# A change to a kernel

A Trainium2 kernel in Tile for eight cores. Each change is traced through the code before it is run; then its result is given, and at the end why.

## The inputs

From the reference program:

~~~python
D_MODEL = 1024
BATCH = 1
SEQ = 512
DEPTH = 2
HEAD_DIM = 64
ROPE_THETA = 10000.0
NORM_EPS = 1e-6
PLE_DIM = 256
BLOCK = 128
A_HEADS = 8
IDX_HEADS = 8
IDX_DIM = 64
TOPK_MAX = 256
B_HEADS = 8
B_KV_HEADS = 2
B_WINDOW = 128
C_HEADS = 8
C_PATTERNS = ((128, 1), (512, 4), (2048, 16))
D_HEADS = 4
D_QK_DIM = 64
D_V_DIM = 128
A_WIDTH = A_HEADS * HEAD_DIM
B_WIDTH = B_HEADS * HEAD_DIM
C_WIDTH = C_HEADS * HEAD_DIM
D_WIDTH = D_HEADS * D_V_DIM
EVEN_SPLITS = (A_WIDTH, HEAD_DIM, HEAD_DIM, IDX_HEADS * IDX_DIM, IDX_DIM, IDX_HEADS, A_WIDTH,
               B_WIDTH, B_KV_HEADS * HEAD_DIM, B_KV_HEADS * HEAD_DIM, B_WIDTH)
ODD_SPLITS = (C_WIDTH, C_WIDTH, C_WIDTH, C_WIDTH,
              D_HEADS * 2 * D_QK_DIM, D_HEADS * 2 * D_QK_DIM, D_WIDTH, D_WIDTH)
kernel_name = 'hybrid_dsa_swa_dilated_diff_trunk'
~~~

The reference program's inputs, by name, type and shape, before any split over the cores:

~~~text
x: bfloat16 [1, 512, 1024]
p: bfloat16 [2, 1, 512, 256]
norm_gain: bfloat16 [2, 1024]
w_in_even: bfloat16 [1, 1024, 3016]
w_out_even: bfloat16 [1, 1024, 1024]
a_q_gain: bfloat16 [1, 64]
a_k_gain: bfloat16 [1, 64]
idx_k_gain: bfloat16 [1, 64]
b_q_gain: bfloat16 [1, 64]
b_k_gain: bfloat16 [1, 64]
b_sinks: bfloat16 [1, 8]
w_in_odd: bfloat16 [1, 1024, 4096]
w_out_odd: bfloat16 [1, 1024, 1024]
c_q_gain: bfloat16 [1, 64]
c_k_gain: bfloat16 [1, 64]
d_q_gain: bfloat16 [1, 64]
d_k_gain: bfloat16 [1, 64]
d_lambda_q1: bfloat16 [1, 64]
d_lambda_k1: bfloat16 [1, 64]
d_lambda_q2: bfloat16 [1, 64]
d_lambda_k2: bfloat16 [1, 64]
d_subln_gain: bfloat16 [1, 128]
ple_norm_gain: bfloat16 [2, 1024]
w_ple_gate: bfloat16 [2, 1024, 1024]
w_ple_proj: bfloat16 [2, 256, 1024]
~~~

## The kernel

This version passes the check below. Parts that the changes do not touch are left out, as marked.

~~~python
import math
import numpy as np
import concourse.bass as bass
from concourse import mybir
NCORE = 8
SEQ = 512
TOK = 64
EPS = 1e-6
NEG = -1e30
NIT = 9
WARM_TOPK = 2
LAMBDA_INIT = 0.8 - 0.6 * math.exp(-0.3)
# ... lines 13 to 24 left out
def _core_tables():
    cos, sin = _rope_tables()
    small = np.zeros((NCORE, 128, 133 + NIT), np.float32)
# ... lines 28 to 44 left out
def _shared_tables():
    cos, sin = _rope_tables()
    bias = np.zeros((128, 1024), np.float32)
# ... lines 48 to 65 left out
def kernel(tc, ins, outs):
    nc = tc.nc
    F32, BF, H = mybir.dt.float32, mybir.dt.bfloat16, mybir.dt.float16
    ACT = mybir.ActivationFunctionType
    OP = mybir.AluOpType
    X = mybir.AxisListType.X
    V, S, G, T = nc.vector, nc.scalar, nc.gpsimd, nc.tensor
    groups = [list(range(NCORE))]
    pid_sp = nc.sync.partition_id()
# ... lines 75 to 84 left out
        np.concatenate([ident_np, fold_np, np.ones((128, 128), np.float32)], 1), name="c_misc"
# ... lines 86 to 90 left out
    with es:
        es.enter_context(tc.manual_schedule())
        cp = es.enter_context(tc.sbuf_pool(name="const", bufs=1))
        wp = es.enter_context(tc.sbuf_pool(name="work", bufs=2))
        pz = es.enter_context(tc.psum_pool(name="pz", bufs=2))
# ... lines 96 to 98 left out
        def ct(shape, dt, name, tag=None):
            return cp.tile(shape, dt, name=name, tag=tag or name)
        banks = [po.tile([128, 2, 256], F32, name=f"bank{i}") for i in range(2)]
        turn = [0]
# ... lines 103 to 109 stand in the diff
        xv = ins["x"][0]
        nc.sync.dma_start(out=xt[0:64, :], in_=xv)
# ... lines 112 to 119 stand in the diff
                eng.dma_start(out=g6[:, i, :], in_=ins[nm][0].partition_broadcast(128))
        we = ins["w_in_even"][0].rearrange("(c p) n -> p c n", p=128)
        def wload(ap, n, name, tag=None):
            t = ct([128, ap.shape[1], n], BF, name, tag)
# ... lines 124 to 128 left out
        nc.sync.dma_start(out=xt[64:128, :], in_=xv)
        gload(nc.scalar, [(1, "a_k_gain"), (2, "idx_k_gain"), (4, "b_k_gain")])
        small = ct([128, 133 + NIT], F32, "small")
        nc.sync.dma_start(out=small[:], in_=small_d[bass.ds(pid_sp * 128, 128), :])
        wiq = wload(we[:, :, 640:1152], 512, "wiq")
# ... lines 134 to 136 left out
        nc.sync.dma_start(out=big[:], in_=big_d[bass.ds(pid_sp * 128, 128), :])
        gload(nc.sync, [(0, "a_q_gain"), (3, "b_q_gain")])
        sink = ct([128, 8], BF, "sink")
        nc.sync.dma_start(out=sink[:], in_=ins["b_sinks"][0].partition_broadcast(128))
        wbq = wload(we[:, :, 1736:2248], 512, "wbq")
        lamv = ct([128, 4, 64], BF, "lamv")
        subg = ct([128, 1], BF, "subg")
        pin = ct([64, 2, 256], BF, "pin")
        waq = ct([128, 8, 512], BF, "waq")
        wgt = ct([128, 8, 2, 512], BF, "wgt")
# ... lines 147 to 153 stand in the diff
        def wg_load(i):
            wgate[i] = wload(ins["w_ple_gate"][i].rearrange("(c p) n -> p c n", p=128), 1024, f"wg{i}", ("wg0", "woe")[i])
        def wp_load(i):
            wproj[i] = wload(ins["w_ple_proj"][i].rearrange("(c p) n -> p c n", p=128), 1024, f"wp{i}", ("wp0", "w2")[i])
        def loads_b():
            nc.sync.dma_start(out=waq[:], in_=we[:, :, 0:512])
            nc.sync.dma_start(out=wgt[:, :, 1, :], in_=we[:, :, 2504:3016])
            nc.sync.dma_start(out=wgt[:, :, 0, :], in_=we[:, :, 1224:1736])
            nc.sync.dma_start(out=pin[:], in_=ins["p"].rearrange("d b t n -> t (d b) n"))
            nc.sync.dma_start(out=rope1[:].rearrange("p a t d -> p (a t d)"), in_=rope_d[:])
            gload(nc.sync, [(5, "c_q_gain"), (6, "d_q_gain"), (7, "c_k_gain"), (8, "d_k_gain")])
            later["woe"] = wload(ins["w_out_even"][0].rearrange("(c p) n -> p c n", p=128), 1024, "woe")
            wg_load(0)
            wp_load(0)
# ... lines 168 to 176 stand in the diff
            later["wdg"] = wload(wod[:, :, 3584:4096], 512, "wdg", "wbq")
            wp_load(1)
            later["woo"] = wload(ins["w_out_odd"][0].rearrange("(c p) n -> p c n", p=128), 1024, "woo", "wgt")
        epsc = ct([128, 1], F32, "epsc")
        G.memset(epsc[:], EPS)
        onesb = ct([128, 128], BF, "onesb")
        G.memset(onesb[:], 1.0)
        vb = ct([64, 10, 128], H, "vb")
# ... lines 185 to 190 stand in the diff
        fold = misc[:, 128:256]
        ones32 = misc[:, 256:384]
        def warm(n, rhs, dst):
            for _ in range(n):
                T.matmul(dst, lhsT=identh[0 : rhs.shape[0], :] if rhs.dtype == H else identb[0 : rhs.shape[0], :], rhs=rhs, start=True, stop=True)
        def rsqrt(out, v, scale=1.0, bias=None, newton=False):
            ln = wp.tile(list(out.shape), F32, name="ln", tag="ln%d" % out.shape[1])
            S.activation(ln[:], v, ACT.Ln, scale=scale, bias=0.0 if bias is None else bias)
            S.activation(out, ln[:], ACT.Exp, scale=-0.5)
            if newton:
                V.scalar_tensor_tensor(ln[:], out, -0.5, out, OP.mult, OP.mult)
                V.tensor_tensor(ln[:], ln[:], v, OP.mult)
                V.scalar_tensor_tensor(out, ln[:], 1.5, out, OP.add, OP.mult)
        def bc(ap, n):
            return ap.unsqueeze(1).to_broadcast([ap.shape[0], n, ap.shape[1]])
        ptx = pt.tile([128, 8, 64], BF, name="ptx", tag="pt")
        for c in range(8):
            T.transpose(ptx[:, c, :], xt[0:64, c * 128 : (c + 1) * 128], identb[0:64, 0:64])
# ... lines 209 to 215 stand in the diff
        V.tensor_copy(gT[:].rearrange("p a c -> p (a c)"), ptg[:])
        xg = wp.tile([128, 8, 64], F32, name="xg", tag="f512", bufs=1)
        hhi = ct([128, 8, 64], H, "hhi")
        hlo = ct([128, 8, 64], H, "hlo")
        V.tensor_tensor(xg[:], ptx[:], gT[:, 0, :].unsqueeze(2).to_broadcast([128, 8, 64]), OP.mult)
        V.tensor_copy(hhi[:], xg[:])
        V.tensor_tensor(hlo[:], xg[:], hhi[:], OP.subtract)
        sqj = wp.tile([128, 1024], BF, name="sqj", tag="P")
        ssx = ct([128, 1], F32, "ssx")
        S.activation(sqj[:], xt[:], ACT.Square, accum_out=ssx[:])
        ms = ct([128, 1], F32, "ms")
        V.tensor_scalar(ms[:], ssx[:], 1.0 / 1024, EPS, OP.mult, OP.add)
        ep = ct([128, 1], F32, "ep")
        V.tensor_scalar(ep[:], ms[:], EPS, None, OP.mult)
# ... lines 230 to 234 left out
        G.tensor_copy(tk[0][0:64, 0, :], g6[0:64, 1, :])
        G.tensor_copy(tk[0][64:128, 0, :], g6[64:128, 2, :])
        G.tensor_copy(tk[0][:, 1, :], g6[:, 4, :])
        G.tensor_tensor(tk[1][:, :, 0:32], bc(sinr[:, 0:32], 2), tk[0][:, :, 32:64], OP.mult)
        G.tensor_tensor(tk[1][:, :, 32:64], bc(sinr[:, 32:64], 2), tk[0][:, :, 0:32], OP.mult)
        G.tensor_tensor(tk[0][:], tk[0][:], bc(cosr, 2), OP.mult)
        hl = (hhi, hlo)
        def proj(out_fn, rhs_fn):
            for c in range(8):
                for i in range(2):
                    for hf in range(2):
                        T.matmul(
                            out_fn(hf),
                            lhsT=hl[i][:, c, :],
                            rhs=rhs_fn(hf, c),
# ... lines 250 to 261 stand in the diff
            E.tensor_tensor(t1, z, cg, OP.mult)
            E.tensor_tensor(t2[:, :, 0:32], z[:, :, 32:64], sg[:, :, 0:32], OP.mult)
            E.tensor_tensor(t2[:, :, 32:64], z[:, :, 0:32], sg[:, :, 32:64], OP.mult)
            E.tensor_tensor(t1, t1, t2[:], OP.add)
        def qtrans(q, name):
            qT = ct([128, 2, 4, 128], H, name + "T")
            for f in range(2):
                tp = pt.tile([128, 4, 128], H, name="tpq", tag="pt")
                for j in range(4):
                    T.transpose(tp[:, j, :], q[:, j, f * 64 : f * 64 + 128], identh[:])
                (S.copy if f else V.tensor_copy)(qT[:, f], tp[:])
            return qT
        zk = pz.tile([128, 512], F32, name="zk", tag="z")
        proj(lambda hf: zk[hf * 64 : hf * 64 + 64, 0:64], lambda hf, c: (wik if hf else wkv)[:, c, 0:64])
        proj(
# ... lines 277 to 281 left out
        for off, n, w, wo in ((0, 64, wkv, 64), (64, 128, w2, 128)):
# ... lines 283 to 293 left out
        V.tensor_reduce(ssk[:], sqk[:], X, OP.add)
        V.tensor_scalar(ssk[:], ssk[:], 1.0 / 64, ep[:], OP.mult, OP.add)
        rsk = wp.tile([128, 2], F32, name="rsk", tag="rsk", bufs=1)
        lnk = wp.tile([128, 2], F32, name="lnk", tag="lnk", bufs=1)
        S.activation(lnk[:], ssk[:], ACT.Ln)
        S.activation(rsk[:], lnk[:], ACT.Exp, scale=-0.5)
        V.tensor_tensor(t2k[:, :, 0:32], zk3[:, :, 32:64], tk[1][:, :, 0:32], OP.mult)
        V.tensor_tensor(t2k[:, :, 32:64], zk3[:, :, 0:32], tk[1][:, :, 32:64], OP.mult)
        V.tensor_tensor(t1k[:], t1k[:], t2k[:], OP.add)
        V.scalar_tensor_tensor(lnk[:], rsk[:], -0.5, rsk[:], OP.mult, OP.mult)
        V.tensor_tensor(lnk[:], lnk[:], ssk[:], OP.mult)
        V.scalar_tensor_tensor(rsk[:], lnk[:], 1.5, rsk[:], OP.add, OP.mult)
        V.tensor_tensor(t1k[:], t1k[:], rsk[:].unsqueeze(2).to_broadcast([128, 2, 64]), OP.mult)
        kq = wp.tile([128, 2, 128], H, name="kq", tag="kq", bufs=1)
        V.tensor_copy(kq[:, :, 0:64], t1k[:])
# ... lines 309 to 318 stand in the diff
        kdst = kTa[:, 2:10].rearrange("p r a t -> p r (a t)")
        with tc.collective(replica_groups=groups, shared_outs=[va[:], vb[:, 2:10], kdst], sems=3) as cc:
            r1, r2, r3 = cc.sems
# ... lines 322 to 324 left out
            G.tensor_copy(waq[0:1, 0, 0:1], kTo[0:1, 0:1])
# ... lines 326 to 329 left out
        t1i = wp.tile([128, 4, 64], F32, name="t1i", tag="t1")
        rope_to(V, t1i[:], ziq, bc(cosr, 4), bc(sinr, 4), 4)
        iqh = wp.tile([128, 4, 192], H, name="iqh", tag="qhl")
# ... lines 333 to 340 stand in the diff
            S.copy(zs_[:], z)
            sq = wp.tile([128, 4, 64], F32, name="sq" + name, tag="sq")
            S.activation(sq[:], z, ACT.Square)
            return zs_, sq
        def q_stat(sq, name):
            ss = wp.tile([128, 4], F32, name="ss", tag="ss")
            V.tensor_reduce(ss[:], sq[:], X, OP.add)
            rs = ct([128, 4], F32, "rs" + name)
            rsqrt(rs[:], ss[:], scale=1.0 / 64, bias=ep[:])
            return rs
        def q_tab(gi, name):
            tb = ct([128, 64], F32, name + "c"), ct([128, 64], F32, name + "s")
            G.tensor_tensor(tb[0][:], cosr, g6[:, gi, :], OP.mult)
            G.tensor_tensor(tb[1][:, 0:32], sinr[:, 0:32], g6[:, gi, 32:64], OP.mult)
            G.tensor_tensor(tb[1][:, 32:64], sinr[:, 32:64], g6[:, gi, 0:32], OP.mult)
            return tb
        def q_rope(zs_, tb, rs):
            t1 = wp.tile([128, 4, 64], F32, name="t1q", tag="t1")
            rope_to(G, t1[:], zs_[:], bc(tb[0][:], 4), bc(tb[1][:], 4), 4)
            G.tensor_tensor(t1[:], t1[:], rs[:].unsqueeze(2).to_broadcast([128, 4, 64]), OP.mult)
            return t1
        def q_hl(t1, name):
            q = wp.tile([128, 4, 192], H, name=name + "h", tag="qhl")
            S.copy(q[:, :, 0:64], t1[:])
            S.copy(q[:, :, 128:192], t1[:])
# ... lines 366 to 378 stand in the diff
                T.matmul(sc[:], lhsT=iqT[:, f, j, :], rhs=ikA, start=(f == 0), stop=(f == 1))
# ... lines 380 to 399 stand in the diff
        G.tensor_tensor(mxs[:], small[:, 133 : 133 + NIT], mx[:].to_broadcast([128, NIT]), OP.mult)
        def sigmoid(out, z, scale=1.0, E=V):
            E.tensor_scalar(z, z, -40.0 / scale, None, OP.max)
            S.activation(out, z, ACT.Exp, scale=-scale)
            S.activation(out, out, ACT.Ln, bias=1.0)
            S.activation(out, out, ACT.Exp, scale=-1.0)
        def gate_mm(w, rhs):
            zg = oh("zg")
            for j in range(4):
# ... lines 409 to 417 stand in the diff
        def silu_b(zz, zc, name, tag=None):
            sg = ct([128, 4, 64], F32, name, tag)
            S.activation(sg[:], zc[:], ACT.Exp, scale=-1.0)
            S.activation(sg[:], sg[:], ACT.Ln, bias=1.0)
            S.activation(sg[:], sg[:], ACT.Exp, scale=-1.0)
            G.tensor_tensor(sg[:], sg[:], zz[:], OP.mult)
            return sg
        def softmax_rows(sp, bias, n, init, perm=None, tg=""):
            sm = wp.tile([128, n], F32, name="sm", tag="sm" + tg)
            m = wp.tile([128, 1], F32, name="m", tag="m")
            V.tensor_tensor_reduce(sm[:], sp, bias, 0.125, init, OP.add, OP.max, m[:])
            nm = wp.tile([128, 1], F32, name="nm", tag="nm")
            V.tensor_scalar(nm[:], m[:], -1.0, None, OP.mult)
            P = wp.tile([128, n], H, name="P", tag="P" + tg)
# ... lines 432 to 442 left out
        st = {}
        def b_scores(j):
            sc = ps.tile([128, 512], F32, name="scb", tag="s")
            for f in range(2):
                T.matmul(sc[:, 0:192], lhsT=st["bqT"][:, f, j, :], rhs=st["kw"][:, :, j // 2, :], start=(f == 0), stop=(f == 1))
            st["sc", j] = sc
        def b_max(j):
            st["sm", j] = softmax_rows(st["sc", j][:, 0:192], big[:, 512:704], 192, sinkf[:, j : j + 1])
        def b_exp(j):
            softmax_exp(st["sm", j])
            st["es", j] = wp.tile([128, 1], F32, name="es_", tag="es_")
            S.activation(st["es", j][:], sinkf[:, j : j + 1], ACT.Exp, bias=st["sm", j][1][:])
        def b_scale(j):
            den = st["sm", j][3]
            V.tensor_tensor(den[:], den[:], st["es", j][:], OP.add)
            scale_rows(st["sm", j][2], den)
        def b_tr(j):
            tp = pt.tile([64, 3, 128], H, name="tpb", tag="pt")
            for s in range(3):
                T.transpose(tp[:, s, :], st["sm", j][2][:, s * 64 : s * 64 + 64], identh[:])
            st["tp", j] = tp
        def b_cp(j):
            st["PT", j] = wp.tile([64, 3, 128], H, name="PTb", tag="PTb")
            S.copy(st["PT", j][:], st["tp", j][:])
        def b_pv(j):
            for hf in range(2):
                for s in range(3):
                    T.matmul(
                        st["oB"][hf * 64 : hf * 64 + 64, j, :],
                        lhsT=st["vw"][:, s, (j // 2) * 64 : (j // 2) * 64 + 64],
                        rhs=st["PT", j][:, s, hf * 64 : hf * 64 + 64],
                        start=(s == 0),
                        stop=(s == 2),
                    )
# ... lines 477 to 492 stand in the diff
                tp = pt.tile([128, 4, 128], H, name="tpq", tag="pt")
                for j in range(4):
                    T.transpose(tp[:, j, :], q[:, j, f * 64 : f * 64 + 128], identh[:])
                st[name, f] = tp
        def qtr_cp(name):
            V.tensor_copy(st[name][:, 0], st[name, 0][:])
            S.copy(st[name][:, 1], st[name, 1][:])
        sinkf = ct([128, 4], F32, "sinkf")
        for hf in range(2):
            G.tensor_copy(
                sinkf[hf * 64 : hf * 64 + 64, :],
                sink[hf * 64 : hf * 64 + 64, :].rearrange("p (j e) -> p e j", e=2)[:, hf],
# ... lines 505 to 561 stand in the diff
            u1 = wp.tile([128, 1], BF, name="u1", tag="u1")
            S.activation(junk2[:], zs[:], ACT.Sign, scale=-1.0, bias=md[:, 1:2], accum_out=ca[:])
# ... lines 564 to 581 stand in the diff
        V.scalar_tensor_tensor(lo[:], mx[:], -5e-7, md[:, 2:3], OP.mult, OP.add)
        mlo = ct([128, 512], BF, "mlo")
        mhi = ct([128, 512], BF, "mhi")
        need = ct([128, 1], F32, "need")
# ... lines 586 to 601 stand in the diff
        aqT = st["aqT"]
        oA = oh("oA")
        perm = ("p (r j i) -> p j r i", "p (j r i) -> p j r i", dict(r=8, j=4))
        def a_scores(j):
            sc = ps.tile([128, 512], F32, name="sca", tag="s")
            for f in range(2):
                T.matmul(sc[:], lhsT=aqT[:, f, j, :], rhs=akA, start=(f == 0), stop=(f == 1))
            return sc
        def a_tr(P):
            tp = pt.tile([128, 4, 128], H, name="tpa", tag="pt")
            for s in range(4):
                T.transpose(tp[:, s, :], P[:, s * 128 : s * 128 + 128], identh[:])
            return tp
        def a_cp(j, tp):
            PT = wp.tile([128, 4, 128], H, name="PT", tag="PT")
# ... lines 617 to 650 left out
        b_scale(2)
        t2_ = a_tr(m2[2])
        a_pv(1, p1)
        b_max(3)
        b_exp(3)
        p2 = a_cp(2, t2_)
        b_tr(2)
# ... lines 658 to 660 left out
        b_scale(3)
        b_cp(2)
        p3 = a_cp(3, t3_)
# ... lines 664 to 694 stand in the diff
            for c in range(8):
                T.matmul(pss[:], lhsT=onesb[:], rhs=sqs[c // 4][:, c % 4, :], start=(c == 0), stop=(c == 7))
            return pss
        def mm4(w, rhs, nk, h, name, k0=0, o=None):
            o = oh(name)
            for n in range(4):
                for kc in range(nk):
                    nn = h * 4 + n
                    T.matmul(o[:, n, :], lhsT=w[:, kc, nn * 128 : (nn + 1) * 128], rhs=rhs(kc), start=(kc == 0), stop=(kc == nk - 1))
            return o
        def square_half(src, name):
            sq = wp.tile([128, 4, 64], BF, name=name, tag="sqh")
            S.activation(sq[:], src, ACT.Square)
            return sq
        def post(i, xin, yt, wo, name, x2):
# ... lines 710 to 713 left out
            for h in range(2):
                V.tensor_tensor(x1[:, HALF[h], :], os_[h][:], xin[:, HALF[h], :], OP.add)
                sqs.append(square_half(x1[:, HALF[h], :], name + "sq"))
                V.scalar_tensor_tensor(
                    hg[:, HALF[h], :], x1[:, HALF[h], :], 1.0 / 32,
                    gT[:, 2 + i, HALF[h]].unsqueeze(2).to_broadcast([128, 4, 64]), OP.mult, OP.mult,
# ... lines 720 to 723 left out
            rsqrt(r[:], pss[:], scale=1.0 / 1024, bias=epsc[:])
            zgs = [mm4(wgate[i], lambda kc: hg[:, kc, :], 8, h, name + "z") for h in range(2)]
            zr = [None, None]
            th = [None, None]
            for h in range(2):
                zr[h] = wp.tile([128, 4, 64], F32, name="zr", tag="zz")
# ... lines 730 to 741 stand in the diff
                yield h
        x2 = ct([128, 8, 64], F32, "x2")
        h1 = ct([128, 8, 64], H, "h1")
        sq2 = []
        for h in post(0, xT[:], yT, later["woe"], "l0", x2[:]):
            V.tensor_tensor(h1[:, HALF[h], :], x2[:, HALF[h], :], gT[:, 1, HALF[h]].unsqueeze(2).to_broadcast([128, 4, 64]), OP.mult)
# ... lines 748 to 750 left out
        V.tensor_scalar(v1[:], pss1[:], 1.0 / 1024, EPS, OP.mult, OP.add)
        hA = ct([128, 8, 512], H, "hA", "wiq")
        vrow = ct([16, 8, 64], F32, "vrow")
        hd = [hA[:, HALF[h], :].rearrange("p c (r t) -> p c r t", r=8) for h in range(2)]
# ... lines 755 to 762 left out
        wg_load(1)
        r1 = ct([128, 64], F32, "r1")
        rsqrt(r1[:], v1[:])
# ... lines 766 to 773 stand in the diff
            V.tensor_tensor_reduce(lj[:], lamv[:, 2 * i, :], lamv[:, 2 * i + 1, :], 1.0, 0.0, OP.mult, OP.add, ls[:, i : i + 1])
        le = ct([128, 2], F32, "le")
        S.activation(le[:], ls[:], ACT.Exp)
        nlam = ct([128, 1], F32, "nlam")
# ... lines 778 to 790 stand in the diff
        for t in range(4):
            T.matmul(pv1[:, t : t + 1], lhsT=vr2[:, t * 128 : t * 128 + 128], rhs=ones32[0:1, 0:1], start=True, stop=True)
        vcol = ct([128, 4], F32, "vcol")
        V.tensor_copy(vcol[:], pv1[:])
        ep1 = ct([128, 4], F32, "ep1")
# ... lines 796 to 808 stand in the diff
            zq = z1[t][:, 0:256].rearrange("p (s d) -> p s d", d=64)
            sq = wp.tile([128, 4, 64], F32, name="sq1", tag="sq")
            S.activation(sq[:], zq, ACT.Square)
            t1 = wp.tile([128, 4, 64], F32, name="t1", tag="t1")
            t2 = wp.tile([128, 4, 64], F32, name="t2", tag="t2")
            V.tensor_tensor(t1[:], zq, t1c[:, t], OP.mult)
            ss = wp.tile([128, 4], F32, name="ss", tag="ss")
            V.tensor_reduce(ss[:], sq[:], X, OP.add)
            rs = wp.tile([128, 4], F32, name="rs", tag="rs")
            rsqrt(rs[:], ss[:], scale=1.0 / 64, bias=ep1[:, t : t + 1])
# ... lines 819 to 827 stand in the diff
            qk = wp.tile([128, 4, 64], H, name="qk", tag="qk")
            V.tensor_tensor(qk[:], t1[:], rs[:].unsqueeze(2).to_broadcast([128, 4, 64]), OP.mult)
            tp = pt.tile([128, 2, 128], H, name="tp1", tag="pt")
            for s in range(2):
                T.transpose(tp[:, s, :], qk[:, 2 * s : 2 * s + 2, :].rearrange("p a d -> p (a d)"), identh[:])
            V.tensor_copy(qT1[:, t, :], tp[:, 0, :])
            S.copy(kT1[:, t, :], tp[:, 1, :])
        ast = {}
        def at_scores(t, hd_):
            n = (t + 1) * 128
            sc = ps.tile([128, 512], F32, name="sc1", tag="s")
            T.matmul(
                sc[:, 0:n],
                lhsT=qT1[hd_ * 64 : hd_ * 64 + 64, t, :],
# ... lines 842 to 845 left out
            ast["sc", t, hd_] = sc
        def at_soft(t, hd_):
            n = (t + 1) * 128
            b0 = hd_ * 512 + 512 - n
            ast["sm", t, hd_] = softmax_rows(ast["sc", t, hd_][:, 0:n], bias1[:, b0 : b0 + n], n, -3e38, tg="A")
            softmax_exp(ast["sm", t, hd_])
        def at_scale(t, hd_):
            sm_ = ast["sm", t, hd_]
            scale_rows(sm_[2], sm_[3])
            tp = pt.tile([128, 4, 128], H, name="tpp", tag="pt")
            for s in range(t + 1):
                T.transpose(tp[:, s, :], sm_[2][:, s * 128 : (s + 1) * 128], identh[:])
            ast["tp", t, hd_] = tp
        def at_cp(t, hd_):
# ... lines 860 to 876 stand in the diff
        at_soft(0, 0)
        at_soft(0, 1)
        n_front(2)
        zmm(3)
# ... lines 881 to 886 left out
        n_back(2)
# ... lines 888 to 913 left out
        at_scale(3, 0)
        at_cp(3, 0)
        at_scale(3, 1)
# ... lines 917 to 922 stand in the diff
        with tc.collective(replica_groups=groups, shared_outs=[a2o], sems=1) as cc:
            (recv,) = cc.sems
            cc.remote_dma_broadcast_einops(a2o, a2i, remote_sem=recv, rearrange="R p S f -> S p R f")
            cc.wait_inc(recv, 16, acquire=[a2o])
        y1 = ct([128, 8, 64], H, "y1", "yT")
        rc = a2r[:].rearrange("p (j e) a t -> p e a j t", e=2)
        od = wp.tile([128, 4, 64], F32, name="od", tag="t1")
        V.scalar_tensor_tensor(od[:], rc[:, 1, 1], nlam[:], rc[:, 0, 1], OP.mult, OP.add)
        sqd = wp.tile([128, 4, 64], BF, name="sqd", tag="sqh")
        S.activation(sqd[:], od[:], ACT.Square)
        pd = ps.tile([128, 256], F32, name="pd", tag="s")
        T.matmul(pd[:], lhsT=onesb[:], rhs=sqd[:].rearrange("p h t -> p (h t)"), start=True, stop=True)
        oc = wp.tile([128, 4, 64], F32, name="oc", tag="t2")
        V.tensor_tensor(oc[:], rc[:, 0, 0], rc[:, 1, 0], OP.add)
# ... lines 937 to 958 left out
~~~

## The check

Each version is built for the chip and then run in the instruction-level simulator with its race detector on. The run must end, and the outputs must be finite and agree with the reference within bounds. A version can fail by a data race, a semaphore race, a deadlock, NaN or inf, wrong values, a read of memory that it has not written, or a refusal by the build. The simulator fills memory that was never written with NaN and refuses most reads of bytes that still belong to an earlier tile. Tile gives a tile its slot at its first write; tiles of one tag take their slots in the order in which the code first writes them, while other ready work may be reordered; a deadlock over slots is found when the kernel is built.

## Change 1, to the kernel above

~~~diff
--- before.py
+++ after.py
@@ -103,7 +103,7 @@
         def oh(name, shape=(128, 4, 64)):
             i = turn[0] % 4
             turn[0] += 1
-            ap = banks[i // 2][0 : shape[0], i % 2, 0 : int(np.prod(shape[1:]))]
+            ap = banks[i % 2][0 : shape[0], i // 2, 0 : int(np.prod(shape[1:]))]
             return ap.rearrange("p (a b) -> p a b", b=shape[2]) if len(shape) == 3 else ap
         S.preload_act_table_set("natural_log_exp_and_others")
         xt = ct([128, 1024], BF, "xt")
@@ -112,8 +112,8 @@
         identb = ct([128, 128], BF, "identb")
         nc.scalar.dma_start(out=identb[:], in_=identb_d[:])
         gains = ct([32, 128], BF, "gains")
-        nc.scalar.dma_start(out=gains[0:16, :], in_=ins["norm_gain"].rearrange("d (c p) -> (d c) p", p=128))
-        nc.scalar.dma_start(out=gains[16:32, :], in_=ins["ple_norm_gain"].rearrange("d (c p) -> (d c) p", p=128))
+        nc.sync.dma_start(out=gains[0:16, :], in_=ins["norm_gain"].rearrange("d (c p) -> (d c) p", p=128))
+        nc.sync.dma_start(out=gains[16:32, :], in_=ins["ple_norm_gain"].rearrange("d (c p) -> (d c) p", p=128))
         g6 = ct([128, 11, 64], BF, "g6")
         def gload(eng, lst):
             for i, nm in lst:
@@ -147,7 +147,7 @@
         wgate = [None, None]
         wproj = [None, None]
         wod = ins["w_in_odd"][0].rearrange("(c p) n -> p c n", p=128)
-        w5 = ct([128, 8, 448], BF, "w5")
+        w5 = ct([128, 8, 512], BF, "w5")
         bias1 = ct([128, 1024], F32, "bias1")
         rope1 = ct([128, 2, 4, 64], F32, "rope1")
         later = {}
@@ -168,9 +168,13 @@
             for i, nm in enumerate(["d_lambda_q1", "d_lambda_k1", "d_lambda_q2", "d_lambda_k2"]):
                 nc.sync.dma_start(out=lamv[:, i, :], in_=ins[nm][0].partition_broadcast(128))
             nc.sync.dma_start(out=subg[:], in_=ins["d_subln_gain"][0].unsqueeze(1))
-            for i, off in enumerate([0, 2048, 512, 2560, 1024]):
+            for i, off in enumerate([0, 2048, 512, 2560]):
                 nc.sync.dma_start(out=w5[:, :, i * 64 : i * 64 + 64], in_=wod[:, :, bass.ds(pid_sp * 64 + off, 64)])
-            nc.sync.dma_start(out=w5[:, :, 320:448], in_=wod[:, :, bass.ds((pid_sp // 2) * 128 + 3072, 128)])
+            nc.sync.dma_start(
+                out=w5[:, :, bass.ds((pid_sp % 2) * 64 + 256, 64)],
+                in_=wod[:, :, bass.ds(pid_sp * 64 + 1024, 64)],
+            )
+            nc.sync.dma_start(out=w5[:, :, 384:512], in_=wod[:, :, bass.ds((pid_sp // 2) * 128 + 3072, 128)])
             nc.sync.dma_start(out=bias1[:], in_=bias_d[:])
         def loads_c():
             later["wcg"] = wload(wod[:, :, 1536:2048], 512, "wcg", "waq")
@@ -185,6 +189,7 @@
         kTa = ct([128, 10, 4, 64], H, "kTa")
         G.memset(vb[:, 0:2], 0.0)
         G.memset(kTa[:, 0:2], 0.0)
+        G.memset(w5[:, :, 256:384], 0.0)
         identh = ct([128, 128], H, "identh")
         V.tensor_copy(identh[:], identb[:])
         foldb = ct([128, 128], BF, "foldb")
@@ -209,7 +214,7 @@
         ptg = pt.tile([128, 32], BF, name="ptg", tag="pt")
         T.transpose(ptg[:], gains[:], identb[0:32, 0:32])
         scr = ps.tile([128, 512], F32, name="scr", tag="s")
-        warm(9, xt[0:64, 0:512], scr[:])
+        warm(5, identb[:].unsqueeze(1).to_broadcast([128, 4, 128]), scr[:])
         xT = ct([128, 8, 64], F32, "xT")
         S.copy(xT[:], ptx[:])
         gT = ct([128, 4, 8], F32, "gT")
@@ -250,12 +255,18 @@
                             start=(c == 0 and i == 0),
                             stop=(c == 7 and i == 1),
                         )
-        def qproj(w, name):
-            z = pz.tile([128, 512], F32, name="z" + name, tag="z")
-            proj(
-                lambda hf: z[hf * 64 : hf * 64 + 64, 0:256],
-                lambda hf, c: w[:, c, 0:512].rearrange("p (j e d) -> p e j d", e=2, d=64)[:, hf],
-            )
+        def qpart(z, w, c0, c1):
+            for c in range(c0, c1):
+                for i in range(2):
+                    for hf in range(2):
+                        T.matmul(
+                            z[hf * 64 : hf * 64 + 64, 0:256],
+                            lhsT=hl[i][:, c, :],
+                            rhs=w[:, c, :].rearrange("p (j e d) -> p e j d", e=2, d=64)[:, hf],
+                            start=(c == 0 and i == 0),
+                            stop=(c == 7 and i == 1),
+                        )
+        def heads(z):
             return z[:, 0:256].rearrange("p (s d) -> p s d", d=64)
         def rope_to(E, t1, z, cg, sg, nh):
             t2 = wp.tile([128, nh, 64], F32, name="t2", tag="t2")
@@ -309,10 +320,13 @@
         V.tensor_tensor(kq[:, :, 64:128], t1k[:], kq[:, :, 0:64], OP.subtract)
         vo = ct([64, 192], H, "vo")
         S.activation(vo[:], zv[0:64, 0:192], ACT.Copy, scale=rx[0:64, :])
-        ziq = qproj(wiq, "iq")
+        ziqt = pz.tile([128, 512], F32, name="ziq", tag="z")
+        qpart(ziqt, wiq, 0, 5)
         ptk = pt.tile([128, 2, 128], H, name="ptk", tag="pt")
         for s in range(2):
             T.transpose(ptk[:, s, :], kq[:, s, :], identh[:])
+        qpart(ziqt, wiq, 5, 8)
+        ziq = heads(ziqt)
         kTo = ct([128, 256], H, "kTo")
         V.tensor_copy(kTo[:], ptk[:].rearrange("p s t -> p (s t)"))
         va = ct([128, 4, 64], H, "va")
@@ -333,8 +347,9 @@
         V.tensor_copy(iqh[:, :, 0:64], t1i[:])
         S.copy(iqh[:, :, 128:192], t1i[:])
         V.tensor_tensor(iqh[:, :, 64:128], t1i[:], iqh[:, :, 0:64], OP.subtract)
-        zbq = qproj(wbq, "bq")
-        iqT = qtrans(iqh, "iq")
+        zbqt = pz.tile([128, 512], F32, name="zbq", tag="z")
+        qpart(zbqt, wbq, 0, 8)
+        zbq = heads(zbqt)
         V.tensor_copy(foldb[:], fold)
         def q_pre(z, name):
             zs_ = ct([128, 4, 64], F32, "zsb" + name)
@@ -366,13 +381,17 @@
             G.tensor_tensor(q[:, :, 64:128], t1[:], q[:, :, 0:64], OP.subtract)
             return q
         zsb, sqb_ = q_pre(zbq, "b")
-        rsb = q_stat(sqb_, "b")
         tbq = q_tab(3, "tbq")
         taq = q_tab(0, "taq")
+        iqT = qtrans(iqh, "iq")
+        ssb = wp.tile([128, 4], F32, name="ssb", tag="ss")
+        V.tensor_reduce(ssb[:], sqb_[:], X, OP.add)
+        rsb = ct([128, 4], F32, "rsb")
         ikA = kTa[:, 2:10, 1, :]
         akA = kTa[:, 2:10, 0, :]
         acc = ct([128, 512], F32, "acc")
-        t1b = q_rope(zsb, tbq, rsb)
+        t1b = wp.tile([128, 4, 64], F32, name="t1q", tag="t1")
+        rope_to(G, t1b[:], zsb[:], bc(tbq[0][:], 4), bc(tbq[1][:], 4), 4)
         for j in range(4):
             sc = ps.tile([128, 512], F32, name="sc", tag="s")
             for f in range(2):
@@ -380,20 +399,25 @@
             rl = wp.tile([128, 512], F32, name="rl", tag="sm")
             S.activation(rl[:], sc[:], ACT.Relu)
             if j == 0:
+                rsqrt(rsb[:], ssb[:], scale=1.0 / 64, bias=ep[:])
+                G.tensor_tensor(t1b[:], t1b[:], rsb[:].unsqueeze(2).to_broadcast([128, 4, 64]), OP.mult)
+            if j == 0:
                 V.tensor_scalar(acc[:], rl[:], iw[:, 0:1], None, OP.mult)
             else:
                 V.scalar_tensor_tensor(acc[:], rl[:], iw[:, j : j + 1], acc[:], OP.mult, OP.add)
         bqh = q_hl(t1b, "bq")
         am = ct([128, 1], F32, "am")
         V.tensor_reduce(am[:], acc[:], X, OP.max, apply_absolute_value=True)
+        wsc = pz.tile([128, 512], F32, name="wsc", tag="z")
+        warm(6, identb[:].unsqueeze(1).to_broadcast([128, 4, 128]), wsc[:])
         scf = ps.tile([128, 512], F32, name="scf", tag="s")
         T.matmul(scf[:], lhsT=fold, rhs=acc[:], start=True, stop=True)
         pm = oh("pm", (128, 1))
         T.matmul(pm[:], lhsT=fold, rhs=am[:], start=True, stop=True)
+        mx = ct([128, 1], F32, "mx")
+        V.tensor_scalar(mx[:], pm[:], 1.0001, 1e-30, OP.mult, OP.add)
         zs = ct([128, 512], F32, "zs")
         V.tensor_tensor(zs[:], scf[:], big[:, 0:512], OP.add)
-        mx = ct([128, 1], F32, "mx")
-        V.tensor_scalar(mx[:], pm[:], 1.0001, 1e-30, OP.mult, OP.add)
         ktm = ct([128, 3], F32, "ktm")
         V.tensor_scalar(ktm[:], small[:, 130:133], mx[:], None, OP.mult)
         mxs = ct([128, NIT], F32, "mxs")
@@ -409,9 +433,12 @@
                 for c in range(8):
                     T.matmul(zg[:, j, :], lhsT=w[:, c, j * 128 : (j + 1) * 128], rhs=rhs[:, c, :], start=(c == 0), stop=(c == 7))
             return zg
-        def silu_a(zp, scale_bc):
+        def silu(zp, name, tag=None, scale_bc=None):
             zz = wp.tile([128, 4, 64], F32, name="zz", tag="zz")
-            V.tensor_tensor(zz[:], zp, scale_bc, OP.mult)
+            if scale_bc is None:
+                S.copy(zz[:], zp)
+            else:
+                V.tensor_tensor(zz[:], zp, scale_bc, OP.mult)
             zc = wp.tile([128, 4, 64], F32, name="zc", tag="zc")
             G.tensor_scalar(zc[:], zz[:], -40.0, None, OP.max)
             return zz, zc
@@ -477,16 +504,7 @@
         def aq_part(c0):
             if c0 == 0:
                 st["zaq"] = pz.tile([128, 512], F32, name="zaq", tag="z")
-            for c in (c0, c0 + 1):
-                for i in range(2):
-                    for hf in range(2):
-                        T.matmul(
-                            st["zaq"][hf * 64 : hf * 64 + 64, 0:256],
-                            lhsT=hl[i][:, c, :],
-                            rhs=waq[:, c, :].rearrange("p (j e d) -> p e j d", e=2, d=64)[:, hf],
-                            start=(c == 0 and i == 0),
-                            stop=(c == 7 and i == 1),
-                        )
+            qpart(st["zaq"], waq, c0, c0 + 2)
         def qtr_mm(q, name):
             st[name] = ct([128, 2, 4, 128], H, name)
             for f in range(2):
@@ -505,57 +523,79 @@
             )
         rdiag = ct([64, 64], F32, "rdiag")
         G.tensor_scalar(rdiag[:], misc[0:64, 0:64], rx[0:64, :], None, OP.mult)
+        t1c = ct([128, 4, 4, 64], F32, "t1c")
+        t1s = ct([128, 4, 4, 64], F32, "t1s")
+        def tables1(kd):
+            gg = g6[:, 5 + kd, :]
+            G.tensor_tensor(t1c[:, :, kd, :], rope1[:, 0], bc(gg, 4), OP.mult)
+            G.tensor_tensor(t1s[:, :, kd, 0:32], rope1[:, 1, :, 0:32], bc(gg[:, 32:64], 4), OP.mult)
+            G.tensor_tensor(t1s[:, :, kd, 32:64], rope1[:, 1, :, 32:64], bc(gg[:, 0:32], 4), OP.mult)
         def slot(k):
             if k == 0:
                 st["kw"] = ct([128, 3, 2, 64], H, "kw")
                 V.tensor_copy(st["kw"][:], kTa[:, bass.ds(pid_v, 3), 2:4, :])
+                st["prx"] = oh("prx", (128, 64))
+                T.matmul(st["prx"][:], lhsT=ones32[0:64, :], rhs=rdiag[:], start=True, stop=True)
                 qtr_mm(bqh, "bqT")
                 aq_part(0)
+                st["rxb"] = ct([128, 64], F32, "rxb")
+                S.copy(st["rxb"][:], st["prx"][:])
+                st["hn"] = ct([128, 8, 64], H, "hn")
+                G.tensor_tensor(st["hn"][:], xg[:], bc(st["rxb"][:], 8), OP.mult)
             elif k == 1:
                 qtr_cp("bqT")
                 aq_part(2)
-                st["prx"] = oh("prx", (128, 64))
-                T.matmul(st["prx"][:], lhsT=ones32[0:64, :], rhs=rdiag[:], start=True, stop=True)
+                tables1(0)
+                tables1(1)
             elif k == 2:
+                st["oB"] = oh("oB")
                 b_scores(0)
                 aq_part(4)
                 st["vw"] = ct([64, 3, 128], H, "vw")
                 V.tensor_copy(st["vw"][:], vb[:, bass.ds(pid_v, 3), :])
-                st["rxb"] = ct([128, 64], F32, "rxb")
-                S.copy(st["rxb"][:], st["prx"][:])
-                st["oB"] = oh("oB")
             elif k == 3:
                 b_max(0)
                 b_scores(1)
                 aq_part(6)
             elif k == 4:
+                st["zsa"], st["sqa"] = q_pre(heads(st["zaq"]), "a")
+                st["t1a"] = wp.tile([128, 4, 64], F32, name="t1q", tag="t1")
+                rope_to(G, st["t1a"][:], st["zsa"][:], bc(taq[0][:], 4), bc(taq[1][:], 4), 4)
+                b_max(1)
+                st["zgb"] = gate_mm(wgt[:, :, 1], st["hn"])
+            elif k == 5:
                 b_exp(0)
-                b_max(1)
-            elif k == 5:
+                st["ssa"] = wp.tile([128, 4], F32, name="ssa", tag="ss")
+                V.tensor_reduce(st["ssa"][:], st["sqa"][:], X, OP.add)
+                st["zga"] = gate_mm(wgt[:, :, 0], st["hn"])
+            elif k == 6:
                 b_exp(1)
+                st["rsa"] = ct([128, 4], F32, "rsa")
+                rsqrt(st["rsa"][:], st["ssa"][:], scale=1.0 / 64, bias=ep[:])
+                G.tensor_tensor(st["t1a"][:], st["t1a"][:], st["rsa"][:].unsqueeze(2).to_broadcast([128, 4, 64]), OP.mult)
+                tables1(2)
                 b_scale(0)
-            elif k == 6:
-                st["zsa"], st["sqa"] = q_pre(st["zaq"][:, 0:256].rearrange("p (s d) -> p s d", d=64), "a")
-                b_scale(1)
-                b_tr(0)
                 b_scores(2)
             elif k == 7:
+                st["gb"] = silu(st["zgb"][:], "sgb")
+                b_tr(0)
+                b_scale(1)
+                b_scores(3)
+            elif k == 8:
                 b_cp(0)
-                st["rsa"] = q_stat(st["sqa"], "a")
                 b_tr(1)
-                b_scores(3)
-                st["t1a"] = q_rope(st["zsa"], taq, st["rsa"])
-            elif k == 8:
-                b_cp(1)
                 b_max(2)
-                b_pv(0)
+                st["ga"] = silu(st["zga"][:], "sga")
         ktab = ktm[:]
         junk = ct([128, 512], BF, "junk")
         junk2 = ct([128, 512], BF, "junk2")
         md = wp.tile([128, 3], F32, name="md", tag="md")
         V.tensor_scalar(md[:], ktab, 2.0 / 5, mx[:], OP.mult, OP.subtract)
         w = 2.0
+        fst = pz.tile([128, 512], F32, name="fst", tag="z")
         for k in range(NIT):
+            if k == 6:
+                wsc2 = pz.tile([128, 512], F32, name="wsc2", tag="z")
             cd = wp.tile([128, 1], F32, name="cd", tag="cd")
             ca = wp.tile([128, 1], F32, name="ca", tag="ca")
             u0 = wp.tile([128, 1], BF, name="u0", tag="u0")
@@ -564,18 +604,17 @@
             V.tensor_scalar(junk[:], zs[:], md[:, 0:1], 0.0, OP.is_lt, OP.add, accum_out=cd[:])
             V.tensor_scalar(u1[:], ca[:], 256.0, None, OP.is_le)
             V.tensor_scalar(u0[:], cd[:], 384.5, None, OP.is_le)
-            fs = pz.tile([128, 512], F32, name="fs", tag="z")
-            T.matmul(fs[:, 0:1], lhsT=foldb[:], rhs=u1[:], start=True, stop=False)
-            T.matmul(fs[:, 0:1], lhsT=foldb[:], rhs=u0[:], start=False, stop=True)
+            fs = fst[:, k : k + 1]
+            T.matmul(fs, lhsT=foldb[:], rhs=u1[:], start=True, stop=False)
+            T.matmul(fs, lhsT=foldb[:], rhs=u0[:], start=False, stop=True)
             bs = wp.tile([128, 3], F32, name="bs", tag="bs")
             V.scalar_tensor_tensor(bs[:], ktab, -4.0 * w / 25, md[:], OP.mult, OP.add)
             slot(k)
-            if k > 2:
-                warm(WARM_TOPK, wiq[:, 0, 0:511], fs[:, 1:512])
+            if k > 5:
+                warm(WARM_TOPK, wiq[:, 0, 0:512], wsc2[:])
             md = wp.tile([128, 3], F32, name="md", tag="md")
-            V.scalar_tensor_tensor(md[:], fs[:, 0:1].to_broadcast([128, 3]), mxs[:, k : k + 1], bs[:], OP.mult, OP.add)
+            V.scalar_tensor_tensor(md[:], fs.to_broadcast([128, 3]), mxs[:, k : k + 1], bs[:], OP.mult, OP.add)
             w = w / 5
-        b_exp(2)
         lo = ct([128, 1], F32, "lo")
         hi = ct([128, 1], F32, "hi")
         V.scalar_tensor_tensor(hi[:], mx[:], w + 5e-7, md[:, 2:3], OP.mult, OP.add)
@@ -586,16 +625,23 @@
         V.tensor_scalar(mhi[:], zs[:], hi[:], 0.0, OP.is_gt, OP.add, accum_out=need[:])
         V.tensor_scalar(mlo[:], zs[:], lo[:], None, OP.is_ge)
         aqh = q_hl(st["t1a"], "aq")
+        b_cp(1)
+        b_exp(2)
         V.tensor_scalar(need[:], need[:], -1.0, 128.0, OP.mult, OP.add)
         pre = ct([128, 512], F32, "pre", "acc")
         V.tensor_tensor_scan(pre[:], mlo[:], mhi[:], 0.0, OP.add, OP.subtract)
+        b_pv(0)
         b_pv(1)
-        scr2 = pz.tile([128, 512], F32, name="scr2", tag="z")
-        warm(3, wiq[:, 0, 0:512], scr2[:])
+        warm(2, wiq[:, 0, 0:512], wsc2[:])
         qtr_mm(aqh, "aqT")
+        warm(8, wiq[:, 0, 0:512], wsc2[:])
+        for f in range(2):
+            S.copy(st["aqT"][:, f], st["aqT", f][:])
+        tables1(3)
+        sgb = silu_b(*st["gb"], "sgb")
+        sga = silu_b(*st["ga"], "sga")
         selb = ct([128, 512], BF, "selb", "junk")
         V.scalar_tensor_tensor(selb[:], pre[:], need[:], mlo[:], OP.is_le, OP.mult)
-        qtr_cp("aqT")
         V.tensor_tensor(selb[:], selb[:], mhi[:], OP.max)
         abias = ct([128, 512], F32, "abias", "zs")
         V.tensor_scalar(abias[:], selb[:], -1.0, -NEG, OP.add, OP.mult)
@@ -664,31 +710,17 @@
         b_tr(3)
         b_pv(2)
         a_pv(3, p3)
-        zgb = gate_mm(wgt[:, :, 1], hhi)
-        zga = gate_mm(wgt[:, :, 0], hhi)
         b_cp(3)
         b_pv(3)
         ptp = pt.tile([128, 4, 64], BF, name="ptp", tag="pt")
         for d in range(2):
             for c in range(2):
                 T.transpose(ptp[:, d * 2 + c, :], pin[:, d, c * 128 : (c + 1) * 128], identb[0:64, 0:64])
-        rxb4 = st["rxb"][:].unsqueeze(1).to_broadcast([128, 4, 64])
-        zzb, zcb = silu_a(zgb[:], rxb4)
-        zza, zca = silu_a(zga[:], rxb4)
-        sgb = silu_b(zzb, zcb, "sgb")
-        sga = silu_b(zza, zca, "sga")
         V.tensor_tensor(yT[:, 4:8, :], sgb[:], st["oB"][:], OP.mult)
         V.tensor_tensor(yT[:, 0:4, :], sga[:], oA[:], OP.mult)
         pT = ct([128, 4, 64], BF, "pT")
         S.copy(pT[:], ptp[:])
         loads_c()
-        t1c = ct([128, 4, 4, 64], F32, "t1c")
-        t1s = ct([128, 4, 4, 64], F32, "t1s")
-        for kd in range(4):
-            gg = g6[:, 5 + kd, :]
-            G.tensor_tensor(t1c[:, :, kd, :], rope1[:, 0], bc(gg, 4), OP.mult)
-            G.tensor_tensor(t1s[:, :, kd, 0:32], rope1[:, 1, :, 0:32], bc(gg[:, 32:64], 4), OP.mult)
-            G.tensor_tensor(t1s[:, :, kd, 32:64], rope1[:, 1, :, 32:64], bc(gg[:, 0:32], 4), OP.mult)
         HALF = (slice(0, 4), slice(4, 8))
         def colsum(sqs):
             pss = ps.tile([128, 64], F32, name="pss", tag="s")
@@ -730,12 +762,8 @@
                 V.tensor_tensor(zr[h][:], zgs[h][:], bc(r[:], 4), OP.mult)
                 V.tensor_scalar(zr[h][:], zr[h][:], -40.0 / 32, None, OP.max)
                 th[h] = wp.tile([128, 4, 64], F32, name="thp", tag="zc")
-            for h in range(2):
-                S.activation(th[h][:], zr[h][:], ACT.Exp, scale=-32.0)
-            for h in range(2):
-                S.activation(th[h][:], th[h][:], ACT.Ln, bias=1.0)
-            for h in range(2):
-                S.activation(th[h][:], th[h][:], ACT.Exp, scale=-1.0)
+            for h, i_ in ((0, 0), (0, 1), (1, 0), (0, 2), (1, 1), (1, 2)):
+                S.activation(th[h][:], (zr if i_ == 0 else th)[h][:], (ACT.Exp, ACT.Ln, ACT.Exp)[i_], scale=(-32.0, 1.0, -1.0)[i_], bias=(0.0, 1.0, 0.0)[i_])
             for h in range(2):
                 V.tensor_tensor(th[h][:], th[h][:], pps[h][:], OP.mult)
                 V.tensor_tensor(x2[:, HALF[h], :], th[h][:], x1[:, HALF[h], :], OP.add)
@@ -766,8 +794,8 @@
         r14 = r1[:].unsqueeze(1).to_broadcast([128, 4, 64])
         zgc = gate_mm(later["wcg"], h1)
         zgd = gate_mm(later["wdg"], h1)
-        zzc, zcc = silu_a(zgc[:], r14)
-        zzd, zcd = silu_a(zgd[:], r14)
+        gc = silu(zgc[:], "sgc", scale_bc=r14)
+        gd = silu(zgd[:], "sgd", scale_bc=r14)
         lj = wp.tile([128, 64], F32, name="lj", tag="lj", bufs=1)
         ls = ct([128, 2], F32, "ls")
         for i in range(2):
@@ -778,13 +806,11 @@
         V.scalar_tensor_tensor(nlam[:], le[:, 1:2], -LAMBDA_INIT, le[:, 0:1], OP.add, OP.subtract)
         sub1 = ct([128, 1], F32, "sub1")
         V.tensor_scalar(sub1[:], subg[:], 1.0 - LAMBDA_INIT, None, OP.mult)
-        sgc = silu_b(zzc, zcc, "sgc", "mlo")
-        sgd = silu_b(zzd, zcd, "sgd", "mhi")
         z1 = {}
         def zmm(t):
             z1[t] = pz.tile([128, 512], F32, name="z1", tag="z")
             for c in range(8):
-                T.matmul(z1[t][:, 0:448], lhsT=hA[:, c, t * 128 : t * 128 + 128], rhs=w5[:, c, :], start=(c == 0), stop=(c == 7))
+                T.matmul(z1[t][:], lhsT=hA[:, c, t * 128 : t * 128 + 128], rhs=w5[:, c, :], start=(c == 0), stop=(c == 7))
         zmm(0)
         pv1 = ps.tile([128, 4], F32, name="pv1", tag="s")
         vr2 = vrow[0:1].rearrange("p r t -> p (r t)")
@@ -796,13 +822,9 @@
         V.tensor_scalar(ep1[:], vcol[:], EPS, None, OP.mult)
         rcol = ct([128, 4], F32, "rcol")
         rsqrt(rcol[:], vcol[:])
-        rpar = ct([128, 2, 4], F32, "rpar")
-        for e in range(2):
-            G.tensor_tensor(rpar[:, e, :], rcol[:], small[:, 128 + e : 129 + e].to_broadcast([128, 4]), OP.mult)
         qT1 = ct([128, 4, 128], H, "qT1", "zsbb")
         kT1 = ct([128, 4, 128], H, "kT1", "zsba")
-        vc = ct([128, 4, 128], H, "vc", "sgb")
-        vd = ct([128, 4, 128], H, "vd", "sga")
+        vcd = ct([128, 4, 256], H, "vcd", "aqT")
         a2 = ct([128, 8, 2, 64], H, "a2", "iqT")
         nst = {}
         def n_front(t):
@@ -819,9 +841,7 @@
             V.tensor_tensor(t2[:, :, 0:32], zq[:, :, 32:64], t1s[:, t, :, 0:32], OP.mult)
             V.tensor_tensor(t2[:, :, 32:64], zq[:, :, 0:32], t1s[:, t, :, 32:64], OP.mult)
             G.tensor_tensor(t1[:], t1[:], t2[:], OP.add)
-            S.activation(vc[:, t, 0:64], z1[t][:, 256:320], ACT.Copy, scale=rpar[:, 0, t : t + 1])
-            S.activation(vc[:, t, 64:128], z1[t][:, 256:320], ACT.Copy, scale=rpar[:, 1, t : t + 1])
-            S.activation(vd[:, t, :], z1[t][:, 320:448], ACT.Copy, scale=rcol[:, t : t + 1])
+            S.activation(vcd[:, t, :], z1[t][:, 256:512], ACT.Copy, scale=rcol[:, t : t + 1])
             nst[t] = (t1, rs)
         def n_back(t):
             t1, rs = nst[t]
@@ -860,17 +880,16 @@
             PT = wp.tile([128, 4, 128], H, name="PT1", tag="PT")
             (S.copy if hd_ else V.tensor_copy)(PT[:, 0 : t + 1, :], ast["tp", t, hd_][:, 0 : t + 1, :])
             o = oh("o1", (128, 128))
-            vt = vd if hd_ else vc
             for s in range(t + 1):
-                T.matmul(o[:], lhsT=vt[:, s, :], rhs=PT[:, s, :], start=(s == 0), stop=(s == t))
+                T.matmul(o[:], lhsT=vcd[:, s, hd_ * 128 : hd_ * 128 + 128], rhs=PT[:, s, :], start=(s == 0), stop=(s == t))
             ast["o", t, hd_] = o
         def at_out(t, hd_):
             (S.copy if hd_ else V.tensor_copy)(a2[:, 2 * t : 2 * t + 2, hd_, :], ast["o", t, hd_][:].rearrange("p (r t) -> p r t", t=64))
+        zmm(1)
         n_front(0)
-        zmm(1)
-        n_back(0)
         n_front(1)
         zmm(2)
+        n_back(0)
         at_scores(0, 0)
         at_scores(0, 1)
         n_back(1)
@@ -917,6 +936,8 @@
         at_cp(3, 1)
         at_out(3, 0)
         at_out(3, 1)
+        sgd = silu_b(*gd, "sgd", "mhi")
+        sgc = silu_b(*gc, "sgc", "mlo")
         a2r = ct([128, 8, 2, 64], H, "a2r", "bqT")
         a2i = a2[:].rearrange("p s a t -> p s (a t)")
         a2o = a2r[:].rearrange("p s a t -> p s (a t)")
~~~

### Trace

1. The hunks, in order.
- `oh`: index i now picks `banks[i % 2]`, half `i // 2`.
- `gains` loads go to the sync queue.
- `w5` grows from 448 to 512 columns; the C-value load lands at a runtime offset, the D values at 384:512; `G.memset(w5[:, :, 256:384], 0.0)` is added.
- The first `warm` reads a broadcast `identb`.
- `qproj` becomes `qpart`/`heads`; iq is split around the `ptk` transposes; `qtrans(iqh)` moves later.
- b-query statistics are split, with the rsqrt at j == 0; `wsc` is new in tag "z".
- `silu_a` becomes `silu`.
- Slots: `prx`, `hn`, `tables1`, both gate products and the a-query steps are moved.
- Top-k: one `fst` tile with a column per trip, `wsc2` from k = 6.
- After the loop: b steps, `warm`, the aqT copies, `silu_b`.
- `post`: activations interleaved.
- Layer 1: `silu(..., scale_bc=r14)`, `vcd` under tag "aqT", zmm/n_front order, `silu_b` for C and D at the end.

2. `oh`. The map 0..3 → (0,0),(1,0),(0,1),(1,1) is one to one. Printed calls in order: pm 0, prx 1, oB 2, zgb 3, zga 4, oA 5, relative to pm. zga reuses pm's region, and pm was read by `V.tensor_scalar(mx[:], pm[:], ...)` before the loop. oA reuses prx, copied to `rxb` in slot 0. Turn 6 reuses oB, read by `V.tensor_tensor(yT[:, 4:8, :], sgb[:], st["oB"][:], OP.mult)` before `post`. Six calls stood here before as well, so later turns keep their phase. Can a start flag damage a neighbour in the bank? The Trainium skill's PSUM page says a first matmul clears bits over the bank and the written quadrants, not data; each group in `gate_mm` and `b_pv` is finished before the next starts on TensorE, so no partial sum is exposed.

3. `w5`. Is every column written? 0:256 comes from four loads and 384:512 from the D load. Within 256:384, an even core writes 256:320 and an odd core 320:384; the memset supplies the other half. The memset stands before the loads are called: `waq` is loaded by the same `loads_b`, after `G.tensor_copy(waq[0:1, 0, 0:1], kTo[0:1, 0:1])` touches it. Tile then orders the overlapping DMA after the memset. The largest offset is 1*64 + 256, ending at 384. The source `pid_sp * 64 + 1024` is the old fifth offset, so the data are the same.

4. Do the values keep their meaning? The old code scaled one 64-column block into two halves by `small[:, 128 + e]`, a parity mask set in lines not printed. The new code puts the block at (pid % 2) * 64 with zeros beside it. The receiver views partners as `(j e)` and adds `rc[:, 0, 0]` and `rc[:, 1, 0]`, so head 2j must fill rows 0:64 and head 2j+1 rows 64:128, which the offset gives. `vcd[:, s, hd_ * 128 : hd_ * 128 + 128]` selects C for 0 and D for 1, matching the layout. `zmm` writes all 512 columns, one full bank, before `z1[t][:, 256:512]` is read.

5. Tag "z", two slots. First writes run ziq, zbq, wsc, fst, zaq, wsc2. wsc takes ziq's slot after `rope_to(V, t1i[:], ziq, ...)`; fst takes zbq's after `q_pre`. At k = 0, zaq takes wsc's, which has no reader. At k = 6, wsc2 needs zaq gone: `q_pre(heads(st["zaq"]), "a")` read it in slot 4, and aq_part(6) wrote last in slot 3. fst lives to k = 8. No tile waits for a later access, so no cycle forms.

6. Top-k columns. k = 0 writes fst column 0, k = 4 column 4, k = 8 column 8. Each has a start matmul with `u1`, then an accumulating one with `u0`, adjacent on TensorE and in the same column. Clearing earlier columns' bits leaves their data alone, and those columns were already consumed. The `warm` target is now another bank, so nothing overwrites `fs` before `md` reads it.

7. Who writes the inputs of the moved work? `hn` reads `xg` (tag "f512", bufs=1) and `rxb`. Is xg still alive? No other printed tile uses that tag; omitted lines could, but none is seen. G reads only SBUF there, since `S.copy(st["rxb"][:], st["prx"][:])` brings prx out of PSUM; GpSimd cannot reach PSUM. `prx` needs `rdiag`, queued on G before the loop, so G does not wait on itself. `wgt`, `rope1` and gains 5 to 8 come from the same `loads_b` as waq, which slot 0 already needs.

8. Small tags with two buffers. zz/zc: gb is taken in slot 7 and ga in slot 8, and both are consumed by `silu_b` before `post` asks again. In layer 1, gc and gd hold both pairs until after `at_out(3, 1)`; no printed request for either tag lies between. "t1": t1i, t1b, t1a, each predecessor finished. PTb: copies 0 and 1, then `b_pv(0)` and `b_pv(1)` before copy 2. "es_": the third, at `b_exp(2)`, follows `b_scale(0)` in slot 6. "P": the tile written at `b_exp(2)` follows `b_tr(0)` in slot 7.

9. Tag "pt": `b_tr(0)` in slot 7, its copy in slot 8, then `b_tr(1)`, whose copy is issued on ScalarE before the two aqT tiles. `S.copy(st["aqT"][:, f], ...)` needs only those transposes, which need `aqh`. ScalarE's own `aqh` copies are earlier in its queue, and G's subtraction waits on the first of them and on `t1a`. That is acyclic.

10. b query: `ssb` is reduced before the loop; at j == 0 `rsqrt` writes `rsb` and G scales `t1b`, before `q_hl(t1b, "bq")`. Same product, later place. The three aqT ingredients follow the same pattern: `ssa` in slot 5, `rsa` in slot 6, `q_hl` after the loop.

11. Gates: `hn` is xg times the row factor, so the zgb sums equal the earlier scaled ones up to fp16 rounding, and `silu` copies without a scale. Its `name` and `tag` are unused, harmlessly. `silu_b(*gd, "sgd", "mhi")` unpacks zz, zc, name, tag. mhi is 512 × 2 = 1024 bytes and the tile 256 × 4 = 1024.

12. `vcd`: 4 × 256 × 2 = 2048 bytes, equal to aqT's 2 × 4 × 128 × 2, and aqT's last reader is `a_scores`. n_front(0) and n_front(1) fill both t1 and rs buffers; n_back(0) and n_back(1) both read before n_front(2). zmm(2) needs z1[0], all of whose printed reads are in n_front(0).

13. `post` order (0,0),(0,1),(1,0),(0,2),(1,1),(1,2) keeps Exp, Ln, Exp for each half. tables1 runs for 0, 1, 2, 3 before any n_front. The broadcast `identb` has 4 × 128 = 512 columns, the width of `scr`, and is loaded before its first use. SBUF growth is about 2 KiB (w5 and hn).

14. Weighing: no printed line yields a missing writer, a slot cycle or a changed value. The riskiest access is the runtime-offset DMA into `w5` beside the memset. It is closed by `G.memset(w5[:, :, 256:384], 0.0)` covering exactly the half left unwritten, traced earlier than the load. What remains is the unseen lines and whether the builder accepts that destination. The forecast is that the version should pass.

Verdict before the run: it passes the check (chance of passing: 77 in 100).

### Result

The version passed the check.

## Why change 1 passed

A near version read memory that it had not written, or went out of bounds:

~~~text
concourse.bass_interp.WorkerFailure: Worker process crashed during simulation: 1 (exit code 1), 2 (exit code 1), 3 (exit code 1), 4 (exit code 1), 5 (exit code 1), 6 (exit code 1), 7 (exit code 1), 8 (exit code 1)
Worker 1 raised RuntimeError: Attempt to read data for sbuf tensor t1c_577 (id: 89) accessed memory that's partially uninitialized
(The other workers' errors are in this exception's `raised`, and on stderr.)
~~~

From that version to this one:

~~~diff
--- before.py
+++ after.py
@@ -574,4 +574,5 @@
                 rsqrt(st["rsa"][:], st["ssa"][:], scale=1.0 / 64, bias=ep[:])
                 G.tensor_tensor(st["t1a"][:], st["t1a"][:], st["rsa"][:].unsqueeze(2).to_broadcast([128, 4, 64]), OP.mult)
+                tables1(2)
                 b_scale(0)
                 b_scores(2)
@@ -637,4 +638,5 @@
         for f in range(2):
             S.copy(st["aqT"][:, f], st["aqT", f][:])
+        tables1(3)
         sgb = silu_b(*st["gb"], "sgb")
         sga = silu_b(*st["ga"], "sga")
~~~

The near version broke at the layer-1 rope table. Before the change one loop, `for kd in range(4):`, filled `t1c` and `t1s`. The change removes it and defines `tables1(kd)`, which fills a single head column: `t1c[:, :, kd, :]` and the two halves of `t1s[:, :, kd, ...]`. Its reader is unchanged: `V.tensor_tensor(t1[:], zq, t1c[:, t], OP.mult)` takes all four columns of row t.

So four calls are required. `tables1(0)` and `tables1(1)` stand in slot 1, `tables1(2)` in slot 6, and `tables1(3)` after the `aqT` copies. Each runs once, and all come before the first `n_front`.

The near version differs only by lacking `tables1(2)` and `tables1(3)`. Columns 2 and 3 of `t1c` were then never written, and the simulator stopped with "sbuf tensor t1c_577 (id: 89) accessed memory that's partially uninitialized". The message names the tensor, not the instruction; the only printed reader of `t1c` is the quoted multiply in `n_front`. `t1s` had the same gap.

The deciding rule is the check's: a version can fail by a read of memory that it has not written, as this multiply's read of `t1c` did. The column count comes from the code. What the chip would compute from the stale bytes is not run.

The trace in hindsight. The forecast was right. Step 13 decided it with "tables1 runs for 0, 1, 2, 3 before any n_front", true but in one clause: it did not set the four columns written against the full row read. Step 14 ranked the runtime-offset `w5` load as riskiest, while the near run failed on `t1c`. Step 3 placed the memset before that load through a `loads_b` call whose place is in left-out lines; step 7 relied on unseen lines for tag "f512". The pass settles, for the simulator, that the builder takes the runtime destination. One clause is false: step 14 says that the memset covers "exactly the half left unwritten", but columns 256:384 are both halves, and the load then overwrites one of them. Step 3 has this right, and the conclusion stands.

To carry over. When a loop that fills a table is split into separate calls placed among other work, count the calls against the index range that the unchanged reader takes, and check that each call stands before the first read.
